# A change to a kernel

A Trainium2 kernel in raw Bass. Each change is traced through the code before it is run; then its result is given, and at the end why.

## The inputs

From the reference program:

~~~python
D_MODEL = 1024
BATCH = 1
SEQ = 1024
DEPTH = 1
CHUNK = 64
D_MIX = D_MODEL
A_WIDTH = 512
A_GROUPS = 4
A_GROUP_DIM = A_WIDTH // A_GROUPS
A_BLOCK = 128
B_HEADS = 8
B_HEAD_DIM = 64
B_WIDTH = B_HEADS * B_HEAD_DIM
B_KV_DIM = B_HEAD_DIM
IDX_HEADS = 8
IDX_DIM = 64
TOPK_MAX = 256
Q_BLOCK = 128
NORM_EPS = 1e-6
NEG = -1e30
IN_SIZES = (A_WIDTH, A_WIDTH, A_WIDTH,
            B_WIDTH, B_KV_DIM, B_KV_DIM, B_WIDTH,
            IDX_HEADS * IDX_DIM, IDX_DIM, IDX_HEADS)
D_IN = 3272
kernel_name = "hybrid_sgu_dsa_chunk_causal_block"
_drawn_inputs = setup_inputs
def setup_inputs(seed: int = 0) -> dict:
    key = jax.random.key(seed)
    ks = jax.random.split(key, 11)
    f32 = jnp.float32
    return {
        "x": jax.random.normal(ks[0], (BATCH, SEQ, D_MODEL), f32),
        "norm_gain": 1.0 + 0.02 * jax.random.normal(ks[1], (DEPTH, D_MODEL), f32),
        "w_in": jax.random.normal(ks[2], (DEPTH, D_MODEL, D_IN), f32) * D_MODEL ** -0.5,
        "sgu_norm_gain": 1.0 + 0.02 * jax.random.normal(ks[3], (DEPTH, A_WIDTH), f32),
        "sgu_w": jax.random.normal(ks[4], (DEPTH, A_GROUPS, A_BLOCK, A_BLOCK), f32) * A_BLOCK ** -0.5,
        "sgu_b": 1.0 + 0.1 * jax.random.normal(ks[5], (DEPTH, A_GROUPS, A_BLOCK), f32),
        "q_norm_gain": 1.0 + 0.02 * jax.random.normal(ks[6], (DEPTH, B_HEAD_DIM), f32),
        "k_norm_gain": 1.0 + 0.02 * jax.random.normal(ks[7], (DEPTH, B_HEAD_DIM), f32),
        "idx_k_norm_gain": 1.0 + 0.02 * jax.random.normal(ks[8], (DEPTH, IDX_DIM), f32),
        "branch_norm_gain": 1.0 + 0.02 * jax.random.normal(ks[9], (DEPTH, D_MIX), f32),
        "w_out": jax.random.normal(ks[10], (DEPTH, D_MIX, D_MODEL), f32) * D_MIX ** -0.5,
    }
def setup_inputs(seed=0):
    import zlib
    import numpy as np
    out = dict(_drawn_inputs(seed))
    spreads = {}
    factors = {'sgu_norm_gain': 8.0,
     'sgu_b': 2.994,
     'q_norm_gain': 8.0,
     'k_norm_gain': 8.0,
     'branch_norm_gain': 5.554}
    for name, (base, spread) in spreads.items():
        noise = np.random.default_rng([zlib.crc32(name.encode()), seed]).standard_normal(out[name].shape)
        drawn = base * np.exp(spread * noise) if base else spread * noise
        out[name] = __import__('jax').numpy.asarray(drawn.astype(out[name].dtype))
    for name, factor in factors.items():
        out[name] = (out[name] * factor).astype(out[name].dtype)
    return out
~~~

## The kernel

This version passes the check below. Parts that the changes do not touch are left out, as marked.

~~~python
from contextlib import ExitStack
import concourse.bass as bass
from concourse import mybir
F32 = mybir.dt.float32
F32R = mybir.dt.float32r
F16 = mybir.dt.float16
BF16 = mybir.dt.bfloat16
I32 = mybir.dt.int32
I8 = mybir.dt.int8
ALU = mybir.AluOpType
ACT = mybir.ActivationFunctionType
AX = mybir.AxisListType
P = 128
HALF = 64
# ... lines 15 to 19 left out
def hybrid_block(nc, x, norm_gain, w_in, sgu_norm_gain, sgu_w, sgu_b, q_norm_gain, k_norm_gain,
                 idx_k_norm_gain, branch_norm_gain, w_out, out):
    _, S, D = x.shape
    T = S // P
    KB = D // P
    G = sgu_w.shape[1]
    H = 8
    DH = q_norm_gain.shape[1]
    A_W = G * P
    B_W = H * DH
    T0 = TOPK // P
    IDX_SCALE = (H ** -0.5) * (DH ** -0.5)
    assert (S, D, G, DH, A_W, B_W) == (1024, 1024, 4, 64, 512, 512)
    o_au, o_av, o_az, o_bq = 0, A_W, 2 * A_W, 3 * A_W
    o_bk = o_bq + B_W
    o_bz = o_bk + 2 * DH
    o_iq = o_bz + B_W
    o_ik = o_iq + H * DH
    NKV = 2 * DH
    NIK = DH + H
    N0 = NKV + NIK
    KVI, IQ, BQ, AV, AU, AZ, BZ, O1, O2 = range(9)
    chunk_src = {IQ: o_iq, AV: o_av, AU: o_au, AZ: o_az, BZ: o_bz, BQ: o_bq}
    def unit(c, t):
        return t if c == KVI else T * c + t - T0
    UNITS = unit(BZ, T - 1) + 1
    def keys(t):
        return P * (t + 1)
    WARM_0, WARM_1 = 14, 20
    ROUNDS_FROM = 2
    IQ_W_BEHIND = 2
    SPLIT = 5
    sc_off = {t: sum(keys(s) for s in range(T0, t)) for t in range(T0, T)}
    SC_COLS = sum(keys(t) for t in range(T0, T))
    ctx = ExitStack()
    with ctx:
        def psum(name, shape):
            return ctx.enter_context(nc.psum_tensor(name, shape, F32))
        def sem(name):
            return ctx.enter_context(nc.semaphore(name))
        base = (nc.sbuf_base + 63) // 64 * 64
        size_of = {F32: 4, F32R: 4, I32: 4, F16: 2, BF16: 2, I8: 1}
        top = [base]
        def place(name, shape, dt, at=None):
            n = size_of[dt]
            for s in shape[1:]:
                n *= s
            where = top[0] if at is None else at
            if at is None:
                top[0] = where + (n + 31) // 32 * 32
                assert top[0] <= nc.sbuf_usable_end, (name, top[0] - nc.sbuf_usable_end)
            return nc.alloc_sbuf_tensor_at(name, shape, dt, offset=where)
        w_hi = [place(f"w_hi{i}", [P, KB, BANK], F32R) for i in range(2)]
        w_lo = [place(f"w_lo{i}", [P, KB, BANK], F32R) for i in range(2)]
        NSTAGE = 3
        stage = place("stage", [P, NSTAGE, BANK], F32)
        mixT_hi = place("mixT_hi", [P, KB, P], F32R, at=top[0] - 4 * NSTAGE * BANK)
# ... lines 77 to 216 left out
        qi_lo_done = sem("qi_lo_done")
# ... lines 218 to 283 left out
        for t in range(T):
            tp_plan.append(("sgu", t))
        Q_AT, MIX_AT, YT_AT = 2, 6, (5, 1)
        for t in range(T):
            if t == 0:
                tp_plan.append(("q", 0))
            for h in range(H):
                if h == YT_AT[0]:
                    tp_plan.append(("y", t, 0))
                if h == YT_AT[1] and t > 0:
                    tp_plan.append(("y", t - 1, 1))
                if h == MIX_AT and t > 0:
                    tp_plan += [("m", t - 1, 0), ("m", t - 1, 1)]
                if h == Q_AT and t + 1 < T:
                    tp_plan.append(("q", t + 1))
                tp_plan += [("p", t, h, g) for g in range(1 + (t >= 4))]
        tp_plan += [("y", T - 1, 1), ("m", T - 1, 0), ("m", T - 1, 1)]
        tp_slot = {key: n % 2 for n, key in enumerate(tp_plan)}
        STEPS_BZ = [3] * 8 + [2] * 4
        assert sum(STEPS_BZ) == KB * (T - FREE)
        last_units = {}
        for m in range(len(STEPS_BZ)):
            for n in range(sum(STEPS_BZ[:m]), sum(STEPS_BZ[:m + 1])):
                if n % KB == KB - 1:
                    last_units[m] = FREE + n // KB
        W_FROM = len(STEPS_BZ)
        BY_POOL = 6
        def pv_bank(n):
            return ps_lg[1][:, BANK:2 * BANK] if n < 2 * EARLY else ps_pv[:, :]
        def head_no(t, h):
            return H * t + h
        groups_before = {t: H * t + H * max(0, t - 4) for t in range(T + 1)}
        def last_group(m):
            t, h = divmod(m, H)
            return t, h, int(t >= 4)
        def group_no(t, h, g):
            return groups_before[t] + h * (1 + (t >= 4)) + g
        def tp_release(key):
            kind = key[0]
            if kind == "k":
                return k_lo_done, key[1] + 1
            if kind == "w":
                return sguT_copied, 1
            if kind == "qi":
                return qi_lo_done, 2 * (key[1] - T0) + 2
            if kind == "sgu":
                return gate_ready, key[1] + 1
            if kind == "q":
                return q_lo_done, 2 * key[1] + 2
            if kind == "m":
                return m_lo_done, 2 * key[1] + key[2] + 1
# ... lines 335 to 337 left out
        def w_block(n):
            c, k = divmod(n, KB)
            gain = (g_in if c < O1 else g_out)[:, k:k + 1]
            if c == KVI:
                return kvi_raw[:, k, :], gain, w_hi[0][:, k, 0:N0], w_lo[0][:, k, 0:N0]
            if c == O2:
# ... lines 344 to 348 left out
        def _(sp):
# ... lines 350 to 354 left out
            def load_w(c, k):
# ... lines 356 to 359 left out
                if c < O1:
                    src = w_in[0, P * k:P * (k + 1), chunk_src[c]:chunk_src[c] + BANK]
                else:
                    src = w_out[0, P * k:P * (k + 1), BANK * (c - O1):BANK * (c - O1 + 1)]
# ... lines 364 to 381 left out
            load_w(IQ, 0)
# ... lines 383 to 387 left out
            for t in range(4, T):
                load_x(t)
                if 0 < t - 4 < NSTAGE:
                    load_w(IQ, t - 4)
            for k in range(NSTAGE, KB):
                load_w(IQ, k)
            for k in range(KB):
                load_w(BQ, k)
            def store_z(t):
                sp.wait_ge(proj_evac, unit(BZ, t) + 1)
                sp.dma_start(z_dram[P * t:P * (t + 1), :],
                             nat[:, unit(BZ, t) % 2, :]).then_inc(z_stored[t % 2], 16)
# ... lines 400 to 410 left out
            for c in (AU, AZ, BZ):
# ... lines 412 to 424 left out
            for t in range(T):
                if t == 0:
                    for k in range(NSTAGE):
                        load_w(O1, k)
                elif t + NSTAGE - 1 < KB:
                    load_w(O1, t + NSTAGE - 1)
# ... lines 431 to 474 left out
        def _(pool):
# ... lines 476 to 599 left out
            def last_w(k):
                raw, gain, hi, lo = w_block(KB * O2 + k)
                pool.wait_ge(w_hi_done, KB * O2 + k + 1)
# ... lines 603 to 606 left out
            for k in range(BY_POOL):
# ... lines 608 to 611 left out
        def _(act):
# ... lines 613 to 618 left out
            def hi_w(n):
                c, k = divmod(n, KB)
                if c == KVI:
                    if n == 0:
                        act.wait_ge(g_in_loaded, 16)
                    if k % (KB // 2) == 0:
                        act.wait_ge(kvi_loaded[k // (KB // 2)], 32)
                elif c == O2:
                    act.wait_ge(last_w_loaded[k // 4], 64)
                else:
                    m = n - KB
                    act.wait_ge(stage_loaded[m % NSTAGE], 16 * (m // NSTAGE + 1))
                if n == KB * O1:
                    act.wait_ge(consts_loaded, CONSTS)
                if k == 0 and c >= 2:
                    act.wait_ge(proj_done, T if c == 2 else unit(c - 1, 0))
                raw, gain, hi, _ = w_block(n)
                act.activation(hi, raw, ACT.Copy, scale=gain).then_inc(w_hi_done, 1)
# ... lines 637 to 650 left out
                if t >= 2:
                    act.wait_ge(kvi_used, 3 * (t - 1))
                    act.wait_ge(khat_done, 2 * (t - 1))
                act.activation(kvi[:, t % 2, :], ps_proj[u % 2][:, 0:N0], ACT.Copy,
                               scale=rstd_x[:, t:t + 1]).then_inc(proj_evac, 1)
            def hi_k(t):
                act.wait_ge(kT_done, t + 1)
                if t == 0:
                    act.wait_ge(consts_loaded, CONSTS)
                slot = ps_tp[tp_slot[("k", t)]]
                act.activation(k_hh[:, P * t:P * (t + 1)], slot[:, 0:P], ACT.Copy,
                               scale=gk[:, 0:1]).then_inc(k_hi_done, 1)
                act.activation(ki_hh[:, P * t:P * (t + 1)], slot[:, P:2 * P], ACT.Copy,
                               scale=gik[:, 0:1]).then_inc(k_hi_done, 1)
            hi_x(0)
            for k in range(KB):
                hi_w(k)
            hi_x(1)
            square_x(0)
            square_x(1)
            for t in range(T):
                evac_kvi(t)
                if t + 2 < T:
                    hi_x(t + 2)
                    square_x(t + 2)
                if t > 0:
                    hi_k(t - 1)
                if t >= IQ_W_BEHIND:
                    hi_w(KB + t - IQ_W_BEHIND)
            for k in range(KB - IQ_W_BEHIND, KB):
                hi_w(KB + k)
            nat_free = {
                IQ: lambda t: (qiT_done, t - T0 + 1),
                AV: lambda t: (sgu_done, t + 1),
                AU: lambda t: (ya_done, t + 1),
                AZ: lambda t: (mixA_done, t + 1),
                BZ: lambda t: (z_stored[t % 2], 16 * (t // 2 + 1)),
                BQ: lambda t: (q_stored[t % 2], 16 * (t // 2 + 1)),
            }
            order = [(IQ, t) for t in range(T0, T)] + [(c, t) for c in (BQ, AV, AU, AZ, BZ) for t in range(T)]
            func = {IQ: ACT.Copy, AV: ACT.Gelu_apprx_tanh, AU: ACT.Gelu_apprx_tanh, AZ: ACT.Silu,
                    BZ: ACT.Silu, BQ: ACT.Copy}
            def evac(c, t):
                u = unit(c, t)
                act.wait_ge(proj_done, u + 1)
                i = order.index((c, t))
                if i >= 2:
                    pc, pt = order[i - 2]
                    act.wait_ge(*nat_free[pc](pt))
                if c == BQ:
                    if t == 0:
                        act.wait_ge(kT_done, T)
                    else:
                        act.wait_ge(q_ss, t)
                    act.activation(q_sq_tmp, ps_proj[u % 2][:, :], ACT.Square,
                                   scale=rstd_x[:, t:t + 1]).then_inc(q_sq, 1)
                act.activation(nat[:, u % 2, :], ps_proj[u % 2][:, :], func[c],
                               scale=rstd_x[:, t:t + 1]).then_inc(proj_evac, 1)
            def tanh_z(t):
                u = unit(BZ, t)
                act.wait_ge(proj_done, u + 1)
                act.wait_ge(half_rstd_ready, 1)
                act.wait_ge(z_stored[t % 2], 16 * (t // 2))
                act.activation(nat[:, u % 2, :], ps_proj[u % 2][:, :], ACT.Tanh,
                               scale=half_rstd[:, t:t + 1]).then_inc(z_tanh, 1)
            def hi_qi(t):
# ... lines 717 to 719 left out
                for odd in range(2):
                    bank = ps_tp[tp_slot[("qi", t)]][HALF * odd:HALF * (odd + 1), :]
                    act.copy(qi_stack[t % 2][0:HALF, odd:H:2, :],
                             bank.rearrange("p (h s) -> p h s", h=H // 2)).then_inc(qi_hi_done, 1)
            def relus(t, n):
                for h in range(H):
                    if h == 2 and t + 1 < T:
                        hi_qi(t + 1)
                    if h == 4:
                        hi_w(n)
# ... lines 730 to 735 left out
            for t in range(T0, T):
# ... lines 737 to 740 left out
                evac(IQ, t)
                if t == T0:
                    hi_k(T - 1)
# ... lines 744 to 746 left out
                if t < T0 + 2:
                    hi_w(KB * BQ + 2 * (t - T0))
                    hi_w(KB * BQ + 2 * (t - T0) + 1)
            def w_and(c, t):
                hi_w(KB * (c + 1) + t)
# ... lines 752 to 770 left out
            for t in range(T):
                if t < 2:
                    relus(T - 2 + t, KB * AV + t)
                if t >= 2:
                    w_and(BQ, t)
# ... lines 776 to 778 left out
            for c in (AV, AU, AZ, BZ):
                for t in range(T if c != BZ else FREE):
                    if (c, t) == (BZ, TANH_FROM):
                        tanh_z(t)
                        break
                    evac(c, t)
                    w_and(c, t)
                    if (c, t) == (BZ, 2):
# ... lines 787 to 798 left out
            def hi_pT(t, h):
                m = head_no(t, h)
                for g in range(1 + (t >= 4)):
# ... lines 802 to 808 left out
                    if g == 0 and m == 4 * H + 2:
                        act.wait_ge(w_lo_done, KB * (O2 + 1))
# ... lines 811 to 819 left out
            def y_square(t):
# ... lines 821 to 823 left out
                else:
                    act.wait_ge(w_lo_done, KB * O1 + 6)
                act.activation(ysq[:, :].rearrange("p (k c) -> p k c", c=P), yb[t % 2], ACT.Square,
                               scale=DH ** -0.5).then_inc(y_sq, 1)
            def hi_mix(t):
                for g in range(2):
                    if t == 0 and g == 0:
                        act.wait_ge(w_lo_done, KB * O2)
                    elif t == T - 1 and g == 1 or 0 < t < T - 1:
                        act.wait_ge(out_acc, 2 * t)
                    act.wait_ge(mT_done, 2 * t + g + 1)
                    act.copy(mixT_hi[:, 4 * g:4 * (g + 1), :],
                             ps_tp[tp_slot[("m", t, g)]][:, :].rearrange("p (k s) -> p k s", k=4)
                             ).then_inc(m_hi_done, 1)
            exps(0, 0)
            w_and(BZ, TANH_FROM)
            for t in range(T):
                for h in range(H):
                    m = head_no(t, h)
                    if h == MIX_AT and t > 0:
                        hi_mix(t - 1)
                    if h == Q_AT and t + 1 < T:
                        hi_q(t + 1)
                    if h == 0 and t > 0:
                        copy_yT(t - 1, 1)
                    if h == 4:
                        copy_yT(t, 0)
                    hi_pT(t, h)
                    if m + 1 < T * H:
                        exps(*divmod(m + 1, H))
                    if m in last_units:
                        tanh_z(last_units[m])
                        w_and(BZ, last_units[m])
                    if W_FROM <= m < W_FROM + KB:
                        hi_w(KB * O2 + m - W_FROM)
                    if h == 2 and t > 0:
                        y_square(t - 1)
            copy_yT(T - 1, 1)
            y_square(T - 1)
            hi_mix(T - 1)
        @block.tensor
        def _(pe):
            issued = []
            def tp(key):
                assert tp_plan[len(issued)] == key
                if len(issued) >= 2:
                    pe.wait_ge(*tp_release(issued[-2]))
                issued.append(key)
                return ps_tp[tp_slot[key]]
            def xT(t):
                pe.wait_ge(x_loaded[t % 4], 16 * (t // 4 + 1))
                if t >= 2:
                    pe.wait_ge(x_lo_done, t - 1)
                for k in range(KB):
                    mm = pe.transpose(ps_lg[t % 2][:, P * k:P * (k + 1)], x_in[:, t % 4, P * k:P * (k + 1)],
                                      ident[:, :])
                mm.then_inc(xT_done, 1)
            def project(c, t, between=lambda k: None):
                for k in range(KB):
                    between(k)
                    project_block(c, t, k)
            def project_block(c, t, k):
# ... lines 886 to 892 left out
                if t == (T0 if c == IQ else 0):
                    pe.wait_ge(w_lo_done, KB * c + k + 1)
                hi, lo = w_hi[c % 2], w_lo[c % 2]
                rows = slice(P * t, P * (t + 1))
                for i, (a, b) in enumerate(((xT_hi, hi), (xT_lo, hi), (xT_hi, lo))):
                    mm = pe.matmul(ps_proj[u % 2][:, 0:n], a[:, k, rows], b[:, k, 0:n],
                                   start=(k == 0 and i == 0), stop=(k == KB - 1 and i == 2))
                if k == KB - 1:
                    mm.then_inc(proj_done, 1)
            def kT(t):
                bank = tp(("k", t))
                for i in range(2):
                    pe.wait_ge(khat_done, 2 * t + i + 1)
                    mm = pe.transpose(bank[:, P * i:P * (i + 1)],
                                      khat[:, i, :, :].rearrange("p a d -> p (a d)"), ident[:, :])
                mm.then_inc(kT_done, 1)
            def four_pairs(bank, rows):
                for j in range(H // 2):
                    mm = pe.transpose(bank[:, P * j:P * (j + 1)], rows[:, P * j:P * (j + 1)], ident[:, :])
                return mm
            def qiT(t):
                pe.wait_ge(proj_evac, unit(IQ, t) + 1)
                four_pairs(tp(("qi", t)), nat[:, unit(IQ, t) % 2, :]).then_inc(qiT_done, 1)
            def dot_keys(bank, stack, h, hh, ll, n):
                for a in range(0, n, BANK):
                    b = min(n, a + BANK)
                    pe.matmul(bank[:, a:b], stack[:, h, :], hh[:, a:b], start=True, stop=False)
                    mm = pe.matmul(bank[:, a:b], stack[:, h, :], ll[:, a:b], start=False, stop=True)
                return mm
            def logit(t, h):
                if t == T0 and h == 0:
                    pe.wait_ge(x_lo_done, T)
                    pe.wait_ge(k_lo_done, T)
                m = H * (t - T0) + h
                pe.wait_ge(qi_lo_done, 2 * (t - T0) + h % 2 + 1)
                if m >= 2:
                    pe.wait_ge(relu_done, m - 1)
                dot_keys(ps_lg[m % 2], qi_stack[t % 2], h, ki_hh, ki_ll, keys(t)).then_inc(logits_done, 1)
            def index(t):
                def between(k):
                    if T0 <= t:
                        logit(t, k)
                    if k == 2 and t + 1 < T:
                        qiT(t + 1)
                return between
            def keep_busy(n):
                for _ in range(n):
                    pe.transpose(ps_tp[0][:, 0:P], ident[:, :], ident[:, :])
            pe.wait_ge(ident_ready, 1)
            keep_busy(WARM_0)
            xT(0)
            keep_busy(WARM_1)
            xT(1)
            for t in range(T):
                project(KVI, t)
                if t + 2 < T:
                    xT(t + 2)
                if t > 0:
                    kT(t - 1)
            for t in range(T0, T):
                if t == T0:
                    project(IQ, t)
                else:
                    project(IQ, t, index(t - 2))
                if t == T0:
                    kT(T - 1)
                    pe.wait_ge(sgu_loaded, 16)
                    bank = tp(("w", 0))
                    for g in range(G):
                        mm = pe.transpose(bank[:, P * g:P * (g + 1)], sgu_raw[:, g, :], ident[:, :])
                    mm.then_inc(sguT_done, 1)
            def sgu(t):
                pe.wait_ge(vgain_done, t + 1)
                pe.wait_ge(sguT_masked, 1)
                bank = tp(("sgu", t))
                for g in range(G):
                    mm = pe.matmul(bank[:, P * g:P * (g + 1)], wT_sgu[:, g, :],
                                   nat[:, unit(AV, t) % 2, P * g:P * (g + 1)], start=True, stop=True)
                mm.then_inc(sgu_done, 1)
            for t in range(T):
                if t < 2:
                    project(BQ, t, index(T - 2 + t))
                else:
                    project(BQ, t)
            for t in range(T):
                project(AV, t)
                if t > 1:
                    sgu(t - 2)
            for t in range(T):
                project(AU, t)
# ... lines 983 to 994 left out
            def pT(t, h):
                m = head_no(t, h)
                pe.wait_ge(exp_done, m + 1)
                for g in range(1 + (t >= 4)):
                    bank = tp(("p", t, h, g))
                    for b in range(4 * g, min(t + 1, 4 * g + 4)):
                        mm = pe.transpose(bank[:, P * (b % 4):P * (b % 4 + 1)], probs[m % 2][:, b, :],
                                          ident[:, :])
                    mm.then_inc(pT_done, 1)
            def pv(j):
# ... lines 1005 to 1011 left out
                for b in range(t + 1):
                    for i, part in enumerate((xT_hi, xT_lo)):
                        mm = pe.matmul(pv_bank(j // 2)[:, out_cols], v_hl[:, b, :],
                                       probsT(part, 2 * j)[:, b, :], start=(b == 0 and i == 0),
                                       stop=(b == t and i == 1))
                mm.then_inc(pv_done, 1)
            def turn_y(t, half):
                n = 2 * t + half
                pe.wait_ge(yT_copied, n + 1)
                bank = tp(("y", t, half))
                for h in range(4):
                    mm = pe.transpose(bank[:, P * h:P * (h + 1)], yT[:, h, :], ident[:, :])
                mm.then_inc(yT_done, 1)
            def mT(t, g):
                if g == 1:
                    pe.wait_ge(mixB_done, t + 1)
                bank = tp(("m", t, g))
                for j in range(4):
                    rows = y_a[:, t, P * j:P * (j + 1)] if g == 0 else yb[t % 2][:, j, :]
                    mm = pe.transpose(bank[:, P * j:P * (j + 1)], rows, ident[:, :])
                mm.then_inc(mT_done, 1)
            def out_block(t, n, k):
                hi, lo = w_hi[(O1 + n) % 2], w_lo[(O1 + n) % 2]
                for i, (a, b) in enumerate(((mixT_hi, hi), (mixT_lo, hi), (mixT_hi, lo))):
                    mm = pe.matmul(out_bank(t, n), a[:, k, :], b[:, k, :],
                                   start=(k == 0 and i == 0), stop=(k == KB - 1 and i == 2))
                return mm
            def out_steps(t):
                for n in range(2):
                    for k in range(KB):
# ... lines 1042 to 1044 left out
                                pe.wait_ge(max_done, T * H)
                            elif 2 * t + n > 0:
                                pe.wait_ge(out_ready, 2 * t + n)
                        if t == 0:
                            pe.wait_ge(w_lo_done, KB * (O1 + n) + k + 1)
                            if n == 0 and k == 0:
                                pe.wait_ge(proj_evac, UNITS)
                        mm = out_block(t, n, k)
                        if k == KB - 1:
                            mm.then_inc(out_acc, 1)
                        yield
            for t in range(T):
                project(AZ, t)
            for t in range(FREE):
                if t == 2:
                    qT(0)
                project(BZ, t)
            def last_projections():
                for t in range(FREE, T):
                    for k in range(KB):
                        project_block(BZ, t, k)
                        yield
            pe.wait_ge(act_counted, (T - SPLIT) * 32)
            scores(0, 0)
            scores(0, 1)
            LAST_PV_BEHIND = 3
            STEPS = {7: 3, 0: 3, 1: 2, 2: 2, 3: 2, 4: 2, 5: 1, 6: 1}
            assert sum(STEPS.values()) == 2 * KB
            pending = last_projections()
            for t in range(T):
                for h in range(H):
                    m = head_no(t, h)
                    if h == Q_AT and t + 1 < T:
                        qT(t + 1)
                    steps = STEPS[h]
                    if m < 8 + MIX_AT:
                        steps = STEPS_BZ[m] if m < len(STEPS_BZ) else 0
                    for _ in range(steps):
                        next(pending, None)
                    if h == YT_AT[0]:
                        turn_y(t, 0)
                    if h == YT_AT[1] and t > 0:
                        turn_y(t - 1, 1)
                    if h == MIX_AT and t > 0:
                        mT(t - 1, 0)
                        mT(t - 1, 1)
                        pending = out_steps(t - 1)
                    if m % 2 == 0 and m > 0:
                        pv(m // 2 - 1)
                    pT(t, h)
                    if m + 2 < T * H:
                        scores(*divmod(m + 2, H))
            for _ in range(LAST_PV_BEHIND):
                next(pending)
            pv(T * H // 2 - 1)
            left = 2 * KB - STEPS[7] - LAST_PV_BEHIND
            for i in range(left):
                if i == 2:
                    turn_y(T - 1, 1)
                if i == left - 4:
                    mT(T - 1, 0)
                next(pending)
            mT(T - 1, 1)
            for blocks in (range(4), range(4, KB)):
                for n in range(2):
                    for k in blocks:
                        pe.wait_ge(m_lo_done, 2 * T - 1 + (k >= 4))
# ... lines 1112 to 1115 left out
        def _(dve):
            steps = [0]
            def then(ins):
                steps[0] += 1
                ins.then_inc(dve_step, 1)
                dve.wait_ge(dve_step, steps[0])
# ... lines 1122 to 1145 left out
            def lo_k(t):
                dve.wait_ge(k_hi_done, 2 * (t + 1))
                bank = ps_tp[tp_slot[("k", t)]]
                cols = slice(P * t, P * (t + 1))
                dve.scalar_tensor_tensor(out=k_ll[:, cols], in0=bank[:, 0:P], scalar=gk[:, 0:1],
                                         in1=k_hh[:, cols].bitcast(F32), op0=ALU.mult, op1=ALU.subtract)
                dve.scalar_tensor_tensor(out=ki_ll[:, cols], in0=bank[:, P:2 * P], scalar=gik[:, 0:1],
                                         in1=ki_hh[:, cols].bitcast(F32), op0=ALU.mult,
                                         op1=ALU.subtract).then_inc(k_lo_done, 1)
            dve.wait_ge(dist_ready, 1)
            dve.scalar_tensor_tensor(out=negdist[:, :], in0=dist_i[:, :], scalar=-1.0, in1=dist_i[:, :],
                                     op0=ALU.mult, op1=ALU.min)
            dve.scalar_tensor_tensor(out=near[:, :], in0=dist_i[:, S - TOPK:S], scalar=-1.0,
                                     in1=dist_i[:, S - TOPK:S], op0=ALU.mult,
                                     op1=ALU.min).then_inc(dist_ready, 1)
            def lo_w(n):
                raw, gain, hi, lo = w_block(n)
                dve.wait_ge(w_hi_done, n + 1)
                dve.scalar_tensor_tensor(out=lo, in0=raw, scalar=gain, in1=hi.bitcast(F32), op0=ALU.mult,
                                         op1=ALU.subtract).then_inc(w_lo_done, 1)
            lo_x(0)
            for k in range(KB):
                lo_w(k)
            lo_x(1)
            for t in range(T):
                if t == 1:
                    dve.wait_ge(consts_loaded, CONSTS)
                k_stats(t)
                if t + 2 < T:
                    lo_x(t + 2)
                k_norm(t)
                if t > 0:
                    lo_k(t - 1)
                if t >= IQ_W_BEHIND:
                    lo_w(KB + t - IQ_W_BEHIND)
            for k in range(KB - IQ_W_BEHIND, KB):
                lo_w(KB + k)
            def lo_qi(t):
                for odd in range(2):
                    dve.wait_ge(qi_hi_done, 2 * (t - T0) + odd + 1)
                    bank = ps_tp[tp_slot[("qi", t)]][HALF * odd:HALF * (odd + 1), :]
                    dve.tensor_tensor(qi_stack[t % 2][HALF:P, odd:H:2, :],
                                      bank.rearrange("p (h s) -> p h s", h=H // 2),
                                      qi_stack[t % 2][0:HALF, odd:H:2, :].bitcast(F32),
                                      ALU.subtract).then_inc(qi_lo_done, 1)
            def sum_heads(t, n):
                row = score[:, sc_off[t]:sc_off[t] + keys(t)]
                for h in range(H):
                    if h == 2 and t + 1 < T:
                        lo_qi(t + 1)
                    if h == 4:
                        lo_w(n)
                    m = H * (t - T0) + h
                    dve.wait_ge(relu_done, m + 1)
                    r = relu_sb[:, m % 2, 0:keys(t)]
                    if h == 0:
                        dve.wait_ge(kvi_used, 3 * T)
                        dve.tensor_scalar(row, r, idx_w[:, t, 0:1], None, ALU.mult).then_inc(score_acc, 1)
                    else:
                        dve.wait_ge(score_acc, m)
                        dve.scalar_tensor_tensor(out=row, in0=r, scalar=idx_w[:, t, h:h + 1], in1=row,
                                                 op0=ALU.mult, op1=ALU.add).then_inc(score_acc, 1)
                dve.wait_ge(score_acc, H * (t - T0 + 1))
                then(dve.memset(row[0:HALF, keys(t) - HALF:keys(t)], NEG))
            for t in range(T0, T):
                if t == T0:
                    lo_k(T - 1)
# ... lines 1213 to 1219 left out
                else:
                    lo_w(KB * BQ + 2 * (t - T0))
                    lo_w(KB * BQ + 2 * (t - T0) + 1)
# ... lines 1223 to 1318 left out
            def q_norm(t):
                heads = nat[:, unit(BQ, t) % 2, :].rearrange("p (h d) -> p h d", h=H)
                dve.wait_ge(proj_evac, unit(BQ, t) + 1)
                dve.wait_ge(q_step, 3 * t + 3)
                dve.tensor_tensor(heads, heads, qr[:, :].unsqueeze(2).broadcast_to([P, H, DH]),
                                  ALU.mult).then_inc(q_normed, 1)
# ... lines 1325 to 1331 left out
                    "tiles": list(range(T0, T))}
# ... lines 1333 to 1335 left out
                    dve.wait_ge(q_hi_done, 2 * t + odd + 1)
                    half = slice(HALF * odd, HALF * (odd + 1))
                    dve.scalar_tensor_tensor(
                        out=q_stack[t % 2][HALF:P, odd:H:2, :],
                        in0=ps_tp[tp_slot[("q", t)]][half, :].rearrange("p (h s) -> p h s", h=H // 2),
                        scalar=gq[half, 0:1], in1=q_stack[t % 2][0:HALF, odd:H:2, :].bitcast(F32),
                        op0=ALU.mult, op1=ALU.subtract).then_inc(q_lo_done, 1)
            def background(first, last):
                if first and work["first"]:
                    step_first(work["first"].pop(0))
                if last and work["last"]:
                    step_last(work["last"].pop(0))
                    if not work["last"]:
                        dve.tensor_scalar(delta[:, SPLIT:T], cand[:, SPLIT:T], 31, 1, ALU.arith_shift_right,
                                          ALU.bitwise_or).then_inc(succ_wanted, 1)
                if not work["first"] and work["tiles"][0] < LATE:
                    for _ in select(work["tiles"].pop(0)):
                        pass
            for t in range(T):
                if t == 0:
                    sum_heads(T - 2, KB * AV)
                    then(dve.memset(cand[:, :].bitcast(F32), 0.0))
                if t == 1:
                    sum_heads(T - 1, KB * AV + 1)
                    dve.memset(delta[:, T - 1:T], 0).then_inc(cand_ready, 1)
                if t >= 2:
                    lo_w(KB * AV + t)
                q_sums(t)
                background(True, False)
                q_norm(t)
                background(False, t >= ROUNDS_FROM)
            for t in range(T):
                av_stats(t)
                lo_w(KB * AU + t)
                if t > 1:
                    gate(t - 2)
                background(True, True)
            for t in range(T):
                if t < 2:
                    gate(T - 2 + t)
                lo_w(KB * AZ + t)
                if t > 0:
                    ya_square(t - 1)
                background(True, True)
            for t in range(T):
                if t == 0:
                    ya_square(T - 1)
                lo_w(KB * BZ + t)
                background(True, True)
            for t in range(TANH_FROM - 1):
                lo_w(KB * O1 + t)
                background(True, True)
            while work["last"] or work["tiles"][0] < LATE:
                background(True, True)
# ... lines 1390 to 1400 left out
            def twice_silu(t):
                u = unit(BZ, t)
                rows = nat[:, u % 2, :]
                dve.wait_ge(z_tanh, t - TANH_FROM + 1)
                dve.scalar_tensor_tensor(out=rows, in0=rows, scalar=1.0, in1=ps_proj[u % 2][:, :],
                                         op0=ALU.add, op1=ALU.mult).then_inc(proj_evac, 1)
# ... lines 1407 to 1440 left out
            def y_sums(t):
                dve.wait_ge(y_sq, t + 1)
                dve.tensor_reduce(yss[:, :], ysq[:, :].rearrange("p (h d) -> p h d", h=H), AX.X,
                                  ALU.add).then_inc(y_ss, 1)
# ... lines 1445 to 1458 left out
                dve.tensor_tensor(half, out_bank(t, n).rearrange("p (k c) -> p k c", c=P), half,
                                  ALU.add).then_inc(out_ready, 1)
            for _ in range(3):
                next(late)
            lo_q(0)
            next(late)
            bias_max(0, 0)
            bias_max(0, 1)
            twice_silu(TANH_FROM)
            next(late)
            next(late)
            for t in range(T):
                for h in range(H):
                    m = head_no(t, h)
                    if h == YT_AT[0]:
                        y_rows(t, 0)
                    if h == YT_AT[1] and t > 0:
                        y_rows(t - 1, 1)
                    if h == 1 and t > 1:
                        add_res(t - 2, 0)
                    if h == 6 and t > 1:
                        add_res(t - 2, 1)
                    if h == MIX_AT and t > 0:
                        lo_mix(t - 1, 0)
                        lo_mix(t - 1, 1)
                    if h == Q_AT and t + 1 < T:
                        lo_q(t + 1)
                    if m + 2 < T * H:
                        if t < 4:
                            bias_max(*divmod(m + 2, H))
                    lo_pT(t, h)
                    if t >= 4 and m + 2 < T * H:
                        bias_max(*divmod(m + 2, H))
                    if m in last_units:
                        twice_silu(last_units[m])
                        lo_w(KB * O1 + last_units[m])
                    if h == 2 and t > 0:
                        y_sums(t - 1)
                    if W_FROM + BY_POOL <= m < W_FROM + KB:
                        if m == W_FROM + BY_POOL:
                            dve.wait_ge(w_lo_done, KB * O2 + BY_POOL)
                        lo_w(KB * O2 + m - W_FROM)
                    if m < 2:
                        lo_w(KB * O1 + TANH_FROM - 1 + m)
                    if h in LATE_AT[min(t, 2)]:
                        next(late, None)
            y_rows(T - 1, 1)
            y_sums(T - 1)
            add_res(T - 2, 0)
            lo_mix(T - 1, 0)
            add_res(T - 2, 1)
            lo_mix(T - 1, 1)
            add_res(T - 1, 0)
            add_res(T - 1, 1)
_INS = ["x", "norm_gain", "w_in", "sgu_norm_gain", "sgu_w", "sgu_b", "q_norm_gain", "k_norm_gain",
        "idx_k_norm_gain", "branch_norm_gain", "w_out"]
_OUTS = [((1, 1024, 1024), "float32")]
def kernel(**inputs):
    import numpy as _np
    import concourse.bacc as _bacc
    from concourse import mybir as _mybir
    from concourse.bass_utils import run_bass_kernel_spmd as _run
    nc = _bacc.Bacc("TRN2", target_bir_lowering=False, num_devices=1)
    arrays, args = {}, []
    for name in _INS:
        a = _np.ascontiguousarray(inputs[name])
        arrays[f"in_{name}_dram"] = a
# ... lines 1526 to 1533 left out
~~~

## The check

Each version is built for the chip and then run in the instruction-level simulator with its race detector on. The run must end, and the outputs must be finite and agree with the reference within bounds. A version can fail by a data race, a semaphore race, a deadlock, NaN or inf, wrong values, a read of memory that it has not written, or a refusal by the build. The simulator fills memory that was never written with NaN and refuses most reads of bytes that still belong to an earlier tile.

## Change 1, to the kernel above

~~~diff
--- before.py
+++ after.py
@@ -916,8 +916,10 @@
             def dot_keys(bank, stack, h, hh, ll, n):
                 for a in range(0, n, BANK):
                     b = min(n, a + BANK)
-                    pe.matmul(bank[:, a:b], stack[:, h, :], hh[:, a:b], start=True, stop=False)
-                    mm = pe.matmul(bank[:, a:b], stack[:, h, :], ll[:, a:b], start=False, stop=True)
+                    pe.matmul(bank[:, a:b], stack[0:64, h, :], hh[0:64, a:b], start=True, stop=False)
+                    pe.matmul(bank[:, a:b], stack[64:128, h, :], hh[64:128, a:b], start=False, stop=False)
+                    pe.matmul(bank[:, a:b], stack[0:64, h, :], ll[0:64, a:b], start=False, stop=False)
+                    mm = pe.matmul(bank[:, a:b], stack[64:128, h, :], ll[64:128, a:b], start=False, stop=True)
                 return mm
             def logit(t, h):
                 if t == T0 and h == 0:
~~~

### Trace

1. The only hunk is in `dot_keys`. Each BANK-wide column range had two matmuls over 128 contraction rows. It now has four over 64 rows: `stack[0:64]` with `hh[0:64]`, `stack[64:128]` with `hh[64:128]`, then the same pair with `ll`. The output stays `bank[:, a:b]`. `start` is on the first matmul and `stop` on the fourth. No semaphore is edited.

2. Is the sum still the same? `lo_qi` writes the remainder into `qi_stack[t % 2][HALF:P, odd:H:2, :]` and the rounded copy sits in `[0:HALF, ...]`. `hi_k` writes `k_hh[:, cols]` and `ki_hh[:, cols]` over all partitions, and `lo_k` writes `k_ll` and `ki_ll` the same way. Rows 0-63 plus rows 64-127 of hh, then of ll, are the old contractions cut at row 64. Each product occurs exactly once, so the algebra closes and only the rounding order changes.

3. Are the operands legal? Stationary is [64, 128] and moving is [64, up to 512]. Both start at partition 0 or both at partition 64, and those are allowed row-tile starts. The output starts at PSUM partition 0, has 128 partitions and at most 512 fp32 columns, one bank. The dtypes do not change. Nothing here gives a refusal.

4. Flags by hand, for `logit(4, 0)`: keys(4) = 640, with BANK at 512 as `[P, KB, BANK]` and the comment-free slicing imply. Range a=0, b=512: start clears the bits of the bank and overwrites all 128 partitions, and three matmuls then add. Range a=512, b=640 is in the next bank with its own start. For `logit(7, 7)`, keys = 1024 gives two full ranges. Every column is set by the first matmul before later ones add, provided they land in order, so no group clears another.

5. Are the inputs and the slot still guarded? `pe.wait_ge(qi_lo_done, 2 * (t - T0) + h % 2 + 1)` precedes all four: for t=4, h=0 it is 1, for h=1 it is 2, for t=7, h=7 it is 8. The lo copy follows the hi copy of the same parity, so both halves are ready. `pe.wait_ge(relu_done, m - 1)` starts at m=2 (value 1) and reaches 30 at m=31, the last. The first k reads have `k_lo_done` at T. None of these waits depends on the number of matmuls.

6. Is the completion signal still sound? `mm` is the fourth matmul of the last range, and `.then_inc(logits_done, 1)` is applied once. The Trainium skill's page on TensorE says matmuls start and complete in program order, so the increment covers the earlier ones. Counts stay at one per head, so there is no new deadlock.

7. What do the four matmuls do to each other? The first occupies array rows 0-63 and the second rows 64-127, which are different row groups. The skill's TensorE page says such tiles run concurrently, with starts about 4 ns apart, and that a load into a non-conflicting row group is pulled ahead. No wait stands between matmul 1 and matmul 2, nor between 2 and 3 or 3 and 4.

8. Where do they write? All four target `bank[:, a:b]`: for a=0 the same 2 KiB bank, partitions 0-127, all four quadrants. The skill's PSUM page says different row tiles cannot access one PSUM bank at the same time, that software must synchronise them, and that such writes into one bank × quadrant raise a collision (error 1004 from four fp32 columns up). Here it is 128 to 512 columns.

9. Does in-order completion from step 6 close this? It orders the ends, but streaming of 512 columns lasts far longer than the start gap, so the writes overlap in time. The collision is about simultaneous access, and queue order is not a separator for it. The suspicion stays open as a fault.

10. Is another matmul placed between the row tiles to separate them? In `index`, `logit(t, k)` runs the whole of `dot_keys` before `project_block`, so the pairs are adjacent. `dot_keys` is printed with only the logits as a caller; the body of `scores` is left out.

11. Weighing: values, flags, waits and counts all hold. The one fault is two row tiles accumulating unsynchronised into one bank, met at the first logit of tile 4 and on every later one. The forecast is a PSUM bank conflict reported as a race; the remaining doubt is whether the detector models row-tile concurrency, since otherwise the results would agree.

Verdict before the run: it fails with a data race (chance of passing: 30 in 100).

### Result

The version failed with a data race.

~~~text
PsumBankConflict: PSUM bank conflict (core 0): PE WRITE(ps_lg0) and the earlier PE WRITE(ps_lg0) both use PSUM bank 4, partitions 0-31, and nothing orders them: the earlier instruction is PE instruction #363 and engine PE is only synchronized with PE instructions through #344. PSUM collision: two Tensor Engine matmuls from different row tiles (stationary operands at SBUF partitions 0 and 64, tiling mode 64x128) write the same PSUM bank quadrant (partitions 0-127 and 0-127) without ordering. The PE array runs different row tiles of one tiling mode concurrently; on trn2 this is NRT error 1004 (PSUM_COLLISION) at 4 or more fp32 columns per matmul and silently wrong sums at 1-2 columns.
Prior Instruction I-2616 :  PE Matmult wait:S[qi_lo_done]>=1 out=[dt.float32@ps_lg0_set:[[1024, 128], [1, 384]]] in=[dt.float32r@ki_hh_72_set:[[1024, 64], [1, 384]], dt.float32r@qi_stack0_62_set:[[1024, 64], [1, 128]]] start_tensor_calc=True stop_tensor_calc=False tile_size=(64, 128) tile_position=(0, 0) 
Current Instruction I-2617 :  PE Matmult out=[dt.float32@ps_lg0_set:[[1024, 128], [1, 384]]] in=[dt.float32r@ki_hh_72_set+65536:[[1024, 64], [1, 384]], dt.float32r@qi_stack0_62_set+65536:[[1024, 64], [1, 128]]] start_tensor_calc=False stop_tensor_calc=False tile_size=(64, 128) tile_position=(64, 0) 
~~~

## Trying a fix

Step 8 found it. I-2616 and I-2617 are the first two matmuls of `dot_keys` for `logit(T0, 0)`, at partitions 0 and 64, both writing `ps_lg0`, bank 4, 384 columns (`keys(2)`). The repair must make each row-64 group wait for completion of its row-0 group.

~~~diff
--- before.py
+++ after.py
@@ -216,4 +216,5 @@
         qi_hi_done = sem("qi_hi_done")
         qi_lo_done = sem("qi_lo_done")
+        row_half_done = sem("row_half_done")
         logits_done = sem("logits_done")
         relu_done = sem("relu_done")
@@ -914,10 +915,14 @@
                 pe.wait_ge(proj_evac, unit(IQ, t) + 1)
                 four_pairs(tp(("qi", t)), nat[:, unit(IQ, t) % 2, :]).then_inc(qiT_done, 1)
+            row_halves = [0]
             def dot_keys(bank, stack, h, hh, ll, n):
                 for a in range(0, n, BANK):
                     b = min(n, a + BANK)
                     pe.matmul(bank[:, a:b], stack[0:64, h, :], hh[0:64, a:b], start=True, stop=False)
+                    mm = pe.matmul(bank[:, a:b], stack[0:64, h, :], ll[0:64, a:b], start=False, stop=False)
+                    row_halves[0] += 1
+                    mm.then_inc(row_half_done, 1)
+                    pe.wait_ge(row_half_done, row_halves[0])
                     pe.matmul(bank[:, a:b], stack[64:128, h, :], hh[64:128, a:b], start=False, stop=False)
-                    pe.matmul(bank[:, a:b], stack[0:64, h, :], ll[0:64, a:b], start=False, stop=False)
                     mm = pe.matmul(bank[:, a:b], stack[64:128, h, :], ll[64:128, a:b], start=False, stop=True)
                 return mm
~~~

Both row-0 matmuls now complete before either row-64 matmul starts, and the four 64-row matmuls remain. The next range uses another bank, and `relu_done` orders a logit bank's reuse. The counter rises once per range, followed by its own wait, so no deadlock arises. Remaining risks are the extra semaphore, the new rounding order in the index scores, and the likely use of `dot_keys` by `scores`, whose waits are left out. Chance of passing: 85 in 100.

The patched version passed the check.

The run confirms that the wait on `row_half_done` orders the row tiles and that the values stay within bounds; the patched version was not run on a chip. The patch cures the fault and keeps the four 64-row matmuls, but gives up their overlap within a bank. "The repair must make each row-64 group wait": the reverse order would also do, and so would separate banks whose partial sums are added afterwards. That `scores` uses `dot_keys` stays a guess at left-out lines.

## Why change 1 failed

The rule is on the Trainium skill's PSUM page: different row tiles may not write one bank at the same time, and software must order them. Before the change each matmul covered all 128 rows, so no second row tile existed and queue order was enough. A chip would be harmed: the page measured a collision error at four or more fp32 columns. This kernel on a chip was not run.

The trace in hindsight. The forecast was right. Steps 7 and 8 decided it.

Step 5, "for t=4, h=0 it is 1, for h=1 it is 2, for t=7, h=7 it is 8": with T0 = 2 these are 5, 6 and 12. "Reaches 30 at m=31, the last": the last m is 47, with wait value 46.

Step 11, "the first logit of tile 4": it is tile 2, where `logit(2, 0)` has 384 keys in one range.

Those numbers rested on a guess, since the value of `TOPK` is not printed in the kernel, though the reference program's `TOPK_MAX = 256` points to T0 = 2, and the message's 384 columns at `qi_lo_done` >= 1 confirm it; BANK = 512 in step 4 was inferred too. The result settles step 11's doubt: the checker models row tiles. The patched version's pass bears out step 9: an explicit wait separates the row tiles, where queue order did not.

To carry over. When a contraction is split into matmuls at different SBUF start partitions, check whether the row tiles write the same PSUM bank and quadrant without ordering; completion in issue order does not keep their writes apart.
